# A change to a kernel

A Trainium2 kernel in raw Bass. Each change is traced through the code before it is run; then its result is given, and at the end why.

## The inputs

From the reference program:

~~~python
D_MODEL = 1024
BATCH = 1
SEQ = 512
DEPTH = 2
DEC_BATCH = 8
DEC_SEQ = 8
PAST_LEN = 4096
PAGE_SIZE = 128
POOL_WIDTH = D_MODEL // 2
POOL_WINDOWS = (2, 4, 8, 16)
POOL_GROUPS = len(POOL_WINDOWS)
POOL_GROUP_DIM = POOL_WIDTH // POOL_GROUPS
POOL_BUF = max(POOL_WINDOWS) - 1
RET_WIDTH = D_MODEL - POOL_WIDTH
RET_HEADS = 4
RET_HEAD_DIM = RET_WIDTH // RET_HEADS
RET_CHUNK = 128
ROPE_BASE = 10000.0
IN_WIDTH = POOL_WIDTH + 4 * RET_WIDTH
N_EXPERT_GROUPS = 4
EXPERTS_PER_GROUP = 4
N_EXPERTS = N_EXPERT_GROUPS * EXPERTS_PER_GROUP
EXPERT_TOP_K = 2
D_EXPERT = D_MODEL // 4
RMS_EPS = 1e-6
GN_EPS = 1e-5
kernel_name = "hybrid_pool_retention_hmoe_step"
_drawn_inputs = setup_inputs
def setup_inputs(seed: int = 0) -> dict:
    key = jax.random.key(seed)
    ks = jax.random.split(key, 20)
    f32 = jnp.float32
    nrm = lambda k, s, sc: jax.random.normal(k, s, f32) * sc
    return {
        "x_prompt": nrm(ks[0], (BATCH, SEQ, D_MODEL), 1.0),
        "x_sample": nrm(ks[1], (DEC_BATCH, DEC_SEQ, D_MODEL), 1.0),
        "cache_pool": nrm(ks[2], (DEPTH, DEC_BATCH, POOL_BUF, POOL_WIDTH), 1.0),
        "state_ret": nrm(ks[3], (DEPTH, DEC_BATCH, RET_HEADS, RET_HEAD_DIM, RET_HEAD_DIM), 0.5),
        "norm_mix": 1.0 + nrm(ks[4], (DEPTH, D_MODEL), 0.02),
        "w_in": nrm(ks[5], (DEPTH, D_MODEL, IN_WIDTH), D_MODEL ** -0.5),
        "w_pool": nrm(ks[6], (DEPTH, POOL_GROUPS, POOL_GROUP_DIM, POOL_GROUP_DIM), POOL_GROUP_DIM ** -0.5),
        "pool_scale": 1.0 + nrm(ks[7], (DEPTH, POOL_WIDTH), 0.1),
        "ret_gn": 1.0 + nrm(ks[8], (DEPTH, RET_WIDTH), 0.02),
        "w_out": nrm(ks[9], (DEPTH, D_MODEL, D_MODEL), D_MODEL ** -0.5),
        "norm_ffn": 1.0 + nrm(ks[10], (DEPTH, D_MODEL), 0.02),
        "w_router_group": nrm(ks[11], (DEPTH, D_MODEL, N_EXPERT_GROUPS), D_MODEL ** -0.5),
        "b_router_group": nrm(ks[12], (DEPTH, N_EXPERT_GROUPS), 0.01),
        "w_router_expert": nrm(ks[13], (DEPTH, D_MODEL, N_EXPERTS), D_MODEL ** -0.5),
        "b_router_expert": nrm(ks[14], (DEPTH, N_EXPERTS), 0.01),
        "w_gate": nrm(ks[15], (DEPTH, N_EXPERTS, D_MODEL, D_EXPERT), D_MODEL ** -0.5),
        "w_up": nrm(ks[16], (DEPTH, N_EXPERTS, D_MODEL, D_EXPERT), D_MODEL ** -0.5),
        "w_down": nrm(ks[17], (DEPTH, N_EXPERTS, D_EXPERT, D_MODEL), D_EXPERT ** -0.5),
        "norm_final": 1.0 + nrm(ks[18], (D_MODEL,), 0.02),
    }
def setup_inputs(seed=0):
    import zlib
    import numpy as np
    out = dict(_drawn_inputs(seed))
    spreads = {}
    factors = {'ret_gn': 3.214, 'b_router_group': 2.782, 'b_router_expert': 11.819, 'norm_final': 8.385}
    for name, (base, spread) in spreads.items():
        noise = np.random.default_rng([zlib.crc32(name.encode()), seed]).standard_normal(out[name].shape)
        drawn = base * np.exp(spread * noise) if base else spread * noise
        out[name] = __import__('jax').numpy.asarray(drawn.astype(out[name].dtype))
    for name, factor in factors.items():
        out[name] = (out[name] * factor).astype(out[name].dtype)
    return out
~~~

## The kernel

This version passes the check below. Parts that the changes do not touch are left out, as marked.

~~~python
from contextlib import ExitStack
import numpy as np
import concourse.bass as bass
from concourse import mybir
ALU = mybir.AluOpType
ACT = mybir.ActivationFunctionType
AX = mybir.AxisListType
F32 = mybir.dt.float32
F32R = mybir.dt.float32r
BF16 = mybir.dt.bfloat16
I32 = mybir.dt.int32
U32 = mybir.dt.uint32
P = 128
# ... lines 14 to 17 left out
NT = 5
# ... lines 19 to 25 left out
NE, NG, EPG = 16, 4, 4
# ... lines 27 to 49 left out
def constant_tables():
# ... lines 51 to 62 left out
        same = (i // chunk == j // chunk) & (i >= j)
        e = np.exp(-((j % chunk) + 1.0).astype(f)[:, None, :] * log_g[None, :, None])
        return np.where(same[:, None, :], e, 0).astype(f) * scale
    def row_eps(chunk):
        return EPS_GN * np.exp(-2.0 * ((p % chunk) + 1.0).astype(f)[:, None] * log_g[None])
    def kdecay(chunk):
        return np.exp((chunk - 1.0 - (p % chunk)).astype(f)[:, None] * log_g[None]) * scale
    def kdecay_sample(first):
        late = np.where(np.arange(NH) >= first, f(DECS), f(0))[None]
        return np.exp(((DECS - 1.0 - (p % DECS)).astype(f)[:, None] - late) * log_g[None]) * scale
    invc = np.zeros((NH, 16), f)
    for g, w in enumerate((2, 4, 8, 16)):
        invc[g] = 1.0 / np.minimum(w, np.arange(16) + 1)
    seq_mask = (p[:, None] // DECS == np.arange(DECB)[None]) & (p[:, None] < NSAMP)
    valid = np.ones((P, NT), f)
    valid[NSAMP:, LAST] = 0
    parts = {
        "ident": np.eye(P), "inv": np.broadcast_to(invc[None], (P, NH, 16)),
        "cos": np.cos(ang), "sin": np.sin(ang), "nsin": -np.sin(ang),
        "decay": np.stack([decay(P), decay(DECS)], 1),
        "cosT": np.concatenate([np.cos(ang)[:, :LAST]] * 2, 2).transpose(2, 1, 0),
        "sinT": np.concatenate([np.sin(ang)[:, :LAST], -np.sin(ang)[:, :LAST]], 2).transpose(2, 1, 0),
        "gneps": np.stack([row_eps(P), row_eps(DECS)], 1),
        "kdec": np.stack([kdecay(P)] + [kdecay_sample(0 if L + 1 < NL else LATE) for L in range(NL)], 1),
        "seqm": seq_mask,
        "least": np.broadcast_to(np.where(valid > 0, f(3.5), f(9))[:, :, None], (P, NT, NG)),
        "tie": np.broadcast_to(np.where(np.arange(4)[None] < np.arange(4)[:, None], np.finfo(f).tiny, f(0)), (P, 4, 4)),
        "turn": np.broadcast_to(np.arange(NT, dtype=f) * P, (P, 2 * NT, NT)),
        "nth": np.broadcast_to(np.arange(NT, dtype=f) + 1, (P, 2 * NT, NT)),
        "pair": np.stack([np.broadcast_to(p[:, None], (P, 2 * NT)), np.broadcast_to(np.arange(2 * NT) + 1, (P, 2 * NT))], 2)
        * np.tile(valid, 2)[:, :, None],
    }
    at, cols, n = {}, [], 0
    for k, a in parts.items():
        a = np.asarray(a, f).reshape(P, -1)
        at[k] = (n, n + a.shape[1])
# ... lines 99 to 105 stand in the diff
def build(nc, a, o):
    at, _, _, chunk_decay = constant_tables()
    ncst = max(v[1] for v in at.values())
    rest = (ncst - at["inv"][1]) // len(CST_AT)
    cst_cuts = [0] + [at["inv"][1] + rest * i for i in range(len(CST_AT))] + [ncst]
    ctx = ExitStack()
    with ctx:
        top = [((nc.sbuf_base + 63) // 64) * 64]
        def place(nbytes):
            off = top[0]
            top[0] += (nbytes + 31) // 32 * 32
            assert top[0] <= nc.SBUF_PARTITION_SIZE_BYTES, top[0]
            return off
        def tile(name, shape, dt=F32, off=None):
# ... lines 120 to 126 stand in the diff
        wpool = tile("wpool", [P, NH, P], off=wpool_at)
        pscale = tile("pscale", [P, NH])
        gn_at = place(4096)
        gnrow = tile("gnrow", [P, PW], off=gn_at)
        cpT = tile("cpT", [P, NH, DECB * BUF], off=gn_at + 2048)
        wr = tile("wr", [P, KC, 20])
        gcol = tile("gcol", [P, 2, NL, KC])
        rbias = tile("rbias", [P, 20])
        wring = place(4096 * SPL)
        wh = [tile(f"wh{i}", [P, PW], F32R, off=wring + 2048 * i) for i in range(SPL)]
        wl = [tile(f"wl{i}", [P, PW], F32R, off=wring + 2048 * (SPL + i)) for i in range(SPL)]
        e0 = place(24 * 1024)
        shared = place(48 * 1024)
        slot_at = [e0, shared, shared + 24 * 1024]
        wgu = [tile(f"wgu{s}", [P, KC, 2 * F], off=slot_at[s]) for s in range(3)]
        wdn = [tile(f"wdn{s}", [P, 2, D], off=slot_at[s] + 16 * 1024) for s in range(3)]
        gul = [tile(f"gul{s}", [P, KC, 2 * F], F32R, off=slot_at[s]) for s in range(3)]
        dnl = [tile(f"dnl{s}", [P, 2, D], F32R, off=slot_at[s] + 16 * 1024) for s in range(3)]
        z = tile("z", [P, NT, 4, PW], off=shared)
        x_in = tile("x_in", [P, KC, SEQ + NSAMP], off=shared)
        raw = [tile(f"raw{i}", [P, PW], off=shared + 40 * 1024 + 2048 * i) for i in range(RAW)]
        region = place(40 * 1024)
        hT = tile("hT", [P, KC, TOK], F32R, off=region)
        lT = tile("lT", [P, KC, TOK], F32R, off=region + 20 * 1024)
        xT = tile("xT", [P, KC, TOK], off=region)
        hg = [tile(f"hg{i}", [P, D], off=region + 4096 * i) for i in range(3)]
        y = [tile(f"y{i}", [P, D], off=region + 4096 * (3 + i)) for i in range(3)]
        hgTh = tile("hgTh", [P, KC, P], F32R, off=region + 4096 * 6)
        hgTl = tile("hgTl", [P, KC, P], F32R, off=region + 4096 * 7)
        act = tile("act", [P, F], off=region + 4096 * 9)
        actTh = tile("actTh", [P, 2, P], F32R, off=region + 4096 * 9 + 1024)
        actTl = tile("actTl", [P, 2, P], F32R, off=region + 4096 * 9 + 2048)
        endTh = tile("endTh", [P, 2, P], F32R, off=region + 4096)
        endTl = tile("endTl", [P, 2, P], F32R, off=region + 4096 + 1024)
        pidx = tile("pidx", [P, NT * NE], U32, off=region + 4096 * 9 + 3072)
        tidx = tile("tidx", [P, NT * NE], U32, off=region + 4096 * 9 + 3072 + 320)
        tmpf = tile("tmpf", [P, NT * NE], off=region + 4096 * 9 + 3072 + 640)
# ... lines 164 to 170 stand in the diff
        named = tile("named", [P, 2 * NT, 2 * NE], off=tab + 5760)
        turn1 = tile("turn1", [P, 2 * NT], off=tab + 7104)
        in_turn = tile("in_turn", [P, 2 * NT], off=tab + 7168)
        reached = tile("reached", [P, 2 * NT, NT], off=tab + 7232)
        hotturn = tile("hotturn", [P, 2 * NT, NT], off=tab + 7456)
        small_tab = tile("small_tab", [P, NT * NE], off=tab + 7680)
        hgT = tile("hgT", [P, KC, P], off=region + 4096 * 6)
        actT = tile("actT", [P, 2, P], off=region + 4096 * 9 + 1024)
        back = [tile(f"back{i}", [P, D], off=shared + 4096 * i) for i in range(2 * NT)]
        r12 = place(12 * 1024)
        eh = [tile(f"eh{i}", [P, 2 * PW], F32R, off=wring + 4096 * i if i < 4 else r12 + 4096 * (i - 4)) for i in range(6)]
        gdiag = tile("gdiag", [P, 2, 2, P], off=wring + 8 * 1024)
        unat = tile("unat", [P, NT, PW], off=r12)
        uT_at = place(4 * UW)
        def heads_tile(name, off):
            return tile(name, [P, NH, P], off=off)
        qT, kT = heads_tile("qT", r12), heads_tile("kT", r12 + 2048)
        scT = [heads_tile("scT0", r12 + 6144), heads_tile("scT1", gn_at + 2048)]
        kd = [heads_tile("kd0", r12 + 8192), heads_tile("kd1", e0 + 20 * 1024)]
        rt = [r12 + 8192]
        def route(name, shape, dt=F32):
            off = rt[0]
            rt[0] += (int(np.prod(shape[1:])) * (2 if dt == BF16 else 4) + 31) // 32 * 32
            assert rt[0] <= r12 + 12 * 1024
            return tile(name, shape, dt, off)
        lg = route("lg", [P, NT, 20])
        gd = route("gd", [P, NT, 4])
        gds = route("gds", [P, NT, 4])
# ... lines 199 to 205 stand in the diff
        padded = route("padded", [P, NT, EPG + NE], BF16)
        of_two = route("of_two", [P, NT, EPG + NE], BF16)
        of_four = route("of_four", [P, NT, NE], BF16)
        taken = padded[:, :, EPG:]
        picked = route("picked", [P, 2, NT, NE])
        small = route("small", [P, 16, NT])
        pgate = tile("pgate", [P, 2, NT])
        gate_end = tile("gate_end", [P, 1])
        shut = tile("shut", [P, 1])
        gidx = tile("gidx", [P, 1], U32)
        sidx = tile("sidx", [P, 1], U32)
        most_f = tile("most_f", [P, 1])
        most = tile("most", [P, 1], I32)
        ss = tile("ss", [P, NT])
        ss2 = tile("ss2", [P, NT])
        ssb = tile("ssb", [P, NT])
        rms = tile("rms", [P, NT])
        rstd = tile("rstd", [P, NT])
        bnst = tile("bnst", [P, NH, 6])
        mv = tile("mv", [P, NH, 2])
        gnrt = tile("gnrt", [P, NH])
        gnrs = tile("gnrs", [P, NH])
        gnv = tile("gnv", [P, NH])
        msq = tile("msq", [P, NT])
        eps = tile("eps", [P, 2])
        warm = tile("warm", [P, 3])
        still = tile("still", [P, P], BF16)
        s0_at = [place(4096) for i in range(2)]
        s0 = [tile(f"s0{h}", [P, DECB, P], off=(s0_at + [region + 20 * 1024, region + 24 * 1024])[h]) for h in range(NH)]
        s0_end = [tile(f"s0_end{h}", [P, DECB, P], off=s0_at[h]) for h in range(LATE)]
        kv_end = tile("kv_end", [P, 2 * LATE, P], off=region + 32 * 1024)
        s_out = [s0[2], tile("s_out3", [P, DECB, P], off=region + 32 * 1024)]
        kd_late = tile("kd_late", [P, NH - LATE, P], off=wpool_at)
        st = tile("st", [P, NH, P])
        d_at = place(4 * (TOK + 16 + 2 * UW))
# ... lines 241 to 263 left out
        ps = [twin[i // 2][:, i % 2, :] for i in range(8)]
# ... lines 265 to 272 left out
        dn_ld = [[sem(f"dn_ld{s}_{k}") for k in range(2)] for s in range(3)]
        gu3_ld = [sem(f"gu3_ld{h}") for h in range(2)]; dn3_ld = [sem(f"dn3_ld{k}") for k in range(2)]
        gat = [sem(f"gat{i}") for i in range(3)]
        early_ld = [sem("early_ld0"), sem("early_ld1")]
        xn_st = sem("xn_st"); upool_st = sem("upool_st"); st_st = sem("st_st")
        s0_st = sem("s0_st"); late_st = sem("late_st"); y_sc = [sem(f"y_sc{i}") for i in range(3)]
        out_st = sem("out_st")
        ready0 = sem("ready0"); still_set = sem("still_set"); sq_done = sem("sq_done"); rms_done = sem("rms_done"); xn_done = sem("xn_done")
        tr_done = sem("tr_done"); hi_done = sem("hi_done"); lo_done = sem("lo_done")
        whi = sem("whi"); wlo = sem("wlo"); wpe = sem("wpe"); zmm = sem("zmm")
        zfree = [sem(f"zfree{i}") for i in range(ZB)]
        xmm = sem("xmm"); xw = sem("xw"); xw_part = sem("xw_part"); z_part = sem("z_part"); z_sum = sem("z_sum"); sg_done = sem("sg_done")
        ut_done = sem("ut_done"); uT_done = sem("uT_done"); win_done = sem("win_done"); d_done = sem("d_done")
        yp_done = sem("yp_done"); phi = sem("phi"); plo = sem("plo")
        rope = sem("rope"); kd_done = sem("kd_done"); qk_tr = sem("qk_tr"); qk_ev = sem("qk_ev")
        sc_mm = sem("sc_mm"); sc_ev = sem("sc_ev"); o_mm = sem("o_mm"); kv_mm = sem("kv_mm");         st_ready = sem("st_ready"); o_ev = sem("o_ev"); o_back = sem("o_back"); gn_st = sem("gn_st"); gn_rt = sem("gn_rt")
        gn_free = sem("gn_free"); on_done = sem("on_done"); on_tr = sem("on_tr"); ohi = sem("ohi"); olo = sem("olo")
        vb_done = sem("vb_done"); skv_mm = sem("skv_mm"); s_new = sem("s_new"); s_late = sem("s_late")
        names_p = sem("names_p"); names_b = sem("names_b"); rstd_done = sem("rstd_done"); lg_mm = sem("lg_mm"); exp_out = sem("exp_out")
        xg_done = sem("xg_done")
        taken_done = sem("taken_done"); pos_mm = sem("pos_mm")
        tab_ready = sem("tab_ready"); tab_mm = sem("tab_mm"); tidx_done = sem("tidx_done"); most_done = sem("most_done")
        ghi = sem("ghi"); glo = sem("glo"); gpe = sem("gpe")
        dhi = sem("dhi"); dlo = sem("dlo"); dpe = sem("dpe")
        t_mm = sem("t_mm"); hg_hi = sem("hg_hi"); hg_lo = sem("hg_lo"); silu_done = sem("silu_done")
        act_done = sem("act_done"); at_mm = sem("at_mm"); at_hi = sem("at_hi"); at_lo = sem("at_lo")
        yA = sem("yA"); yV = sem("yV")
        comb = sem("comb"); gdiag_done = sem("gdiag_done"); sum_mm = sem("sum_mm")
        ov = [{k: sem(f"ov{L}_{k}") for k in ("ld", "g", "t", "h", "gu", "s", "a", "at", "aT", "d", "y", "sc")}
              for L in range(NL)]
        dve_chain = sem("dve_chain"); pool_chain = sem("pool_chain")
        def c(name, *shape):
            v = cst[:, at[name][0]:at[name][1]]
            if len(shape) == 1:
                return v.rearrange("p (a b) -> p a b", a=shape[0])
            if len(shape) == 2:
# ... lines 309 to 316 stand in the diff
        def heads(ap):
            return ap.rearrange("p (h d) -> p h d", h=NH)
        def q_turned(h, t):
            return qT[:, h, 0:NSAMP] if t == LAST else z[:, h, OFFS["q"], t * P:(t + 1) * P]
        def keys_there(L, t):
            return (NT + 1) * L + (NT + 1 if t == LAST else t + 1)
        def over(ap, n, dim=1):
            v = ap.unsqueeze(dim)
            shape = list(v.shape)
            shape[dim] = n
            return v.to_broadcast(shape)
        ZUSES = [len(range(b, 5 * NT, ZB)) for b in range(ZB)]
        EUSES = [len(range(s, NE, 3)) for s in range(3)]
        HI_LAST, LO_LAST = slice(SEQ, SEQ + NSAMP), slice(SEQ + NSAMP, TOK)
        def hi_cols(t):
            return HI_LAST if t == LAST else slice(t * P, (t + 1) * P)
        def lo_part(hi, lo, t):
            return (hi, LO_LAST) if t == LAST else (lo, slice(t * P, (t + 1) * P))
        def tokens(t):
            return NSAMP if t == LAST else P
        def term(t, k):
            return back[NT * k + t]
        def end_loads(L):
            return 64 * (L + 1) + (48 if L + 1 == NL else 0)
        def raw_there(eng, L, s):
            S = W_STEPS * L + s
            firsts = len(range(S % RAW, min(S + 1, KC), RAW))
            eng.wait_ge(raw_ld[S % RAW], 16 * (S // RAW + 1 + firsts))
        def mix_hi_done(L):
            return 15 * L - 2
        def mix_lo_done(L):
            return 15 * L - 1
        def ffn_hi_done(L):
            return 15 * L + KC
        def ffn_lo_done(L):
            return 15 * L + KC + 1
# ... lines 353 to 452 left out
        def _(sp):
# ... lines 454 to 532 left out
            def load_cst(i):
                cols = slice(cst_cuts[i], cst_cuts[i + 1])
                sp.dma_start(cst[:, cols], a["cst"][:, cols]).then_inc(cst_ld if i else small_ld, 16)
            def first_loads(s):
# ... lines 537 to 547 left out
                if s == CST_AT[-1] + 1:
                    late_tables(0)
                    sp.dma_start(tri[:, :], a["tri"]).then_inc(cst_ld, 16)
# ... lines 551 to 648 left out
        def _(pool):
            chain = [0]
            def link(ins):
                chain[0] += 1
                ins.then_inc(pool_chain, 1)
                pool.wait_ge(pool_chain, chain[0])
# ... lines 655 to 657 left out
            def rotate(L, t, qk):
# ... lines 659 to 661 left out
                cosb = cs.unsqueeze(1).unsqueeze(1).to_broadcast([P, NH, 2, HALF])
                pool.tensor_tensor(ropA[:, :, :, :], v, cosb, ALU.mult)
                pool.tensor_tensor(ropB[:, :, 0, :], v[:, :, 1, :], over(ns, NH), ALU.mult)
                link(pool.tensor_tensor(ropB[:, :, 1, :], v[:, :, 0, :], over(sn, NH), ALU.mult))
                last = pool.tensor_tensor(v, ropA[:, :, :, :], ropB[:, :, :, :], ALU.add)
# ... lines 667 to 671 left out
            def rotate_turned(L, h):
# ... lines 673 to 678 left out
                link(pool.tensor_tensor(v, turnA[:, :], turnB[:, :], ALU.add))
            def window(L, g):
# ... lines 681 to 684 left out
                for r in range(g + 1):
# ... lines 686 to 688 left out
                    pool.tensor_tensor(dst[:, lo:UW], src[:, lo:UW], src[:, lo - n:UW - n], ALU.add).then_inc(win_done, 1)
# ... lines 690 to 710 left out
            for L in range(NL):
# ... lines 712 to 736 left out
                for h in range(LATE, NH):
# ... lines 738 to 742 left out
                    pool.tensor_tensor(vb[h][:, :, :], over(zq(LAST, "v")[:, h * P:(h + 1) * P], DECB),
                                       c("seqm").unsqueeze(2).to_broadcast([P, DECB, P]), ALU.mult).then_inc(vb_done, 1)
                pool.wait_ge(gain_ld, 64 * L + 16)
                for half in range(2):
                    cols = slice(512 * half, 512 * half + 512)
# ... lines 748 to 757 left out
                pool.tensor_tensor(name_b[:, :, :, :], over(both[:, :, :, :].rearrange("p k t e -> p (k t) e"), 2, 2), blocks, ALU.mult).then_inc(names_b, 1)
# ... lines 759 to 802 left out
        def _(sc):
# ... lines 804 to 818 left out
            def ffn_square(L, t, half):
# ... lines 820 to 822 left out
                cols = slice(512 * half, 512 * half + 512)
# ... lines 824 to 845 left out
            def gate_diagonals():
                sc.wait_ge(gain_ld, end_loads(NL - 1))
                for j, t in enumerate(BY_PE):
                    for k in range(2):
                        if t == LAST:
                            rows = slice(NSAMP * k, NSAMP * k + NSAMP)
# ... lines 852 to 893 left out
            def gu_hi(L, e, s, n, pairs=range(4)):
                X = NE * L + e
                for p in pairs:
# ... lines 897 to 901 left out
                    if not first(e) and not (second(e) and p < 2):
                        sc.wait_ge(gpe, X * 4 + (p - 3))
                    sc.activation(gu_split(e, p)[:, :], gu_pair(wgu, wgu3, e, s, p), ACT.Copy).then_inc(ghi, 1)
            def dn_hi(L, e, s, n, ks=range(2)):
                X = NE * L + e
                for k in ks:
                    sc.wait_ge((dn3_ld if ahead(e) else dn_ld[s])[k], loaded(L, e, s, n) * 16)
                    if final(e):
                        sc.wait_ge(gpe, X * 4 + (k + 1))
                    elif first(e):
                        sc.wait_ge(gpe, (X + 1) * 4 + (k + 1))
                    else:
                        sc.wait_ge(dpe, X * 2 + (k - 1))
                    sc.activation(dn_split(e, k)[:, :], dn_chunk(wdn, wdn3, e, s, k), ACT.Copy).then_inc(dhi, 1)
            def rows_hi(L, e, halves=range(2)):
                for half in halves:
                    ks = slice(4 * half, 4 * half + 4)
                    if first(e) and half == 0:
                        sc.wait_ge(t_mm, rows_turned(L, e, 0) - 1)
                        sc.activation(hgTh[:, 0:2, :], ps[3][:, 0:2 * P].rearrange("p (k c) -> p k c", k=2), ACT.Copy).then_inc(hg_hi, 1)
                        ks = slice(2, 4)
# ... lines 923 to 937 left out
            def expert(L, e, s, n):
                X = NE * L + e
# ... lines 940 to 945 left out
                sc.wait_ge(gpe, X * 4 + 4)
# ... lines 947 to 954 left out
                sc.wait_ge(at_mm, X + 1)
# ... lines 956 to 1156 left out
        def _(pe):
# ... lines 1158 to 1179 left out
            def idle_turns(bank, n):
                for _ in range(n):
                    pe.matmul(ps[bank][:, :], still[:, :], over(still[:, :], 4), start=True, stop=True)
# ... lines 1183 to 1200 left out
            def expert(L, e, s, n):
                X = NE * L + e
                early = isinstance(e, int) and e < 2
                if early:
                    early_gu(L, e, s)
                    if not first(e):
                        pe.wait_ge(act_done, X)
                        act_t().then_inc(at_mm, 1)
                else:
                    pe.wait_ge(act_done, X)
                for p in range(2 if early else 0, 4):
# ... lines 1212 to 1214 left out
                    if p % 2 == 0:
                        pe.wait_ge(hg_lo, X * 2 + (p // 2 + 1))
                    pe.wait_ge(glo, X * 4 + (p + 1))
                    for k in (2 * p, 2 * p + 1):
                        half = slice((k % 2) * PW, (k % 2 + 1) * PW)
# ... lines 1220 to 1226 left out
                if final(e):
                    down(L, e - 1, (s + 2) % 3, 0)
                    pe.wait_ge(act_done, X + 1)
# ... lines 1230 to 1236 left out
                pe.wait_ge(act_done, X + 1)
                act_t().then_inc(at_mm, 1)
            def early_gu(L, e, s):
                X = NE * L + e
# ... lines 1241 to 1244 left out
                for k in range(4):
                    if first(e) and k == 2:
                        pe.wait_ge(hg_hi, rows_split(L, e, 0))
                    pe.wait_ge(glo, X * 4 + (k // 2 + 1))
                    pe.matmul(gu_bank(e)[:, :], hgTh[:, k, :], gu_split(e, k // 2)[:, (k % 2) * PW:(k % 2 + 1) * PW], start=(k == 0), stop=False)
                    pe.matmul(gu_bank(e)[:, :], hgTh[:, k, :], gu_half(gul, gul3, e, s, 0)[:, k, :], start=False, stop=False)
                pe.wait_ge(hg_lo, X * 2 + 1)
# ... lines 1252 to 1255 left out
            def down(L, e, s, k):
                X = NE * L + e
                if k == 0:
                    pe.wait_ge(at_lo, X + 1)
                    if not first(e) and not final(e):
                        pe.wait_ge(yA, X)
                        pe.wait_ge(yV, X)
                pe.wait_ge(dlo, X * 2 + (k + 1))
                for m in range(2):
                    cols = slice(m * 512, (m + 1) * 512)
# ... lines 1266 to 1268 left out
            def win_mm(L, s, t):
# ... lines 1270 to 1274 left out
                if g == 1 and t < LAST:
                    own = slice(t * P, (t + 1) * P)
# ... lines 1277 to 1454 left out
            for L in range(NL):
# ... lines 1456 to 1513 left out
                        back(L)
                        on_t(pe, L, 0)
                        on_t(pe, L, 1)
                    if i == 6:
                        on_t(pe, L, 2)
                        on_t(pe, L, 3)
                    if i == 7:
                        on_t(pe, L, LAST)
                for t in range(NT):
                    for i in range(2 * KC - SPL, 2 * KC - 2):
                        wout_mm(L, i, t)
                    if t >= 2:
                        logits(L, t - 2, range(0, 4))
                    wout_mm(L, 2 * KC - 2, t)
                    wout_mm(L, 2 * KC - 1, t)
                    if t in (2, 3):
                        logits(L, t - 2, range(4, KC))
                    if t:
                        ffn_rows(L, t - 1)
                logits(L, 2, range(4, KC))
                idle_turns(3, 1)
                ffn_rows(L, LAST)
                logits(L, 3, range(4))
                idle_turns(3, 1)
                logits(L, 3, range(4, KC))
                idle_turns(3, 1)
                logits(L, LAST)
                late_old(L, 2, 0)
                idle_turns(3, 2)
                pe.wait_ge(taken_done, 2 * L + 1)
                for u in range(NT):
                    pe.matmul(ps[1][:, u * NE:(NT + 1) * NE], tri[:, P:2 * P], over(taken[:, u, :], NT + 1 - u), start=(u == 0), stop=False)
                for u in range(NT):
                    last = pe.matmul(ps[1][:, u * NE:(u + 1) * NE], tri[:, 0:P], taken[:, u, :], start=False, stop=(u == NT - 1))
                last.then_inc(pos_mm, 1)
                late_new(L, 2, 0)
# ... lines 1550 to 1558 stand in the diff
                for h, n in LATE_STEPS[1:]:
                    late_old(L, h, n)
                    late_new(L, h, n)
                idle_turns(3, 1)
                pe.wait_ge(gat[0], 16 * used(L, 0, 0))
                rows_t(0, t_mm, pair=True)
                experts(pe, lambda e, s, n: expert(L, e, s, n))
                for k in range(2):
                    down(L, NE - 1, (NE - 1) % 3, k)
                idle_turns(0, 4)
                v = ov[L]
                pe.wait_ge(most_done, L + 1)
                n = pe.value_load(most[0:1, 0:1], min_val=0, max_val=2 * TOK)
                with pe.If(n > P):
                    pe.wait_ge(yA, NE * (L + 1))
                    pe.wait_ge(yV, NE * (L + 1))
                    pe.wait_ge(v["a"], 1)
                    for i in range(2 * NT):
                        last = pe.matmul(ps[2][:, 0:NT * 2 * NE], atslot[:, i, :], spread[:, i, :], start=(i == 0), stop=(i == 2 * NT - 1))
                    last.then_inc(v["t"], 1)
                    with pe.Fori(1, (NT - 1) * NE + 1) as i:
                        pe.wait_ge(v["g"], 16 * i)
                        rows_t(0, v["t"])
                        pe.wait_ge(v["h"], 2 * i)
                        pe.wait_ge(v["ld"], 32 * i)
                        for k in range(KC):
                            last = pe.matmul(ps[0][:, :], hgT[:, k, :], wgu[0][:, k, :], start=(k == 0), stop=(k == KC - 1))
                        last.then_inc(v["gu"], 1)
                        pe.wait_ge(v["a"], i + 2)
                        act_t().then_inc(v["at"], 1)
                        pe.wait_ge(v["aT"], i)
                        for m in range(2):
                            for k in range(2):
                                last = pe.matmul(ps[3 + m][:, :], actT[:, k, :], wdn[0][:, k, m * 512:(m + 1) * 512], start=(k == 0), stop=(k == 1))
                        last.then_inc(v["d"], 1)
                        pe.wait_ge(v["y"], i)
# ... lines 1595 to 1616 left out
            gated_rows(LAST, 0, True)
        def o_lo(ve, L, t):
            ve.wait_ge(ohi, NT * L + t + 1)
            low, cols = lo_part(hT, lT, t)
            ve.tensor_tensor(low[:, NH:KC, cols], heads(ps[B_ON[t % 2]][:, :])[:, :, 0:tokens(t)], hT[:, NH:KC, hi_cols(t)].bitcast(F32),
                             ALU.subtract).then_inc(olo, 1)
        def x_add(ve, L, n, t):
            m = NT * n + t
            half = (1, 0, 1)[n]
            ve.wait_ge(xmm, 15 * L + m + 1)
            v = x[0:tokens(t), t, half * 512:(half + 1) * 512]
            if t == LAST:
                ve.tensor_tensor(v, v, ps[B_W[m]][NSAMP:P, :], ALU.add).then_inc(xw_part, 1)
                ve.wait_ge(xw_part, 3 * L + n + 1)
            ve.tensor_tensor(v, v, ps[B_W[m]][0:tokens(t), :], ALU.add).then_inc(xw, 1)
        def routing(ve, L, link, gu_lo, rank_tiles):
            def col(i):
                return small[:, i, :]
            def wide(ap, n):
                return ap.unsqueeze(2).to_broadcast([P, NT, n])
            G = lg[:, :, 0:4]
            link(rank_tiles(L, slice(3, NT)))
            link(ve.tensor_tensor(ohg[:, :, :], rank[:, :, 0:4], c("least", NT), ALU.is_ge))
            group = ohg[:, :, :].unsqueeze(3).to_broadcast([P, NT, NG, EPG])
            place_in_group = rank[:, :, 4:20].rearrange("p t (g j) -> p t g j", g=NG)
            ve.scalar_tensor_tensor(out=taken.rearrange("p t (g j) -> p t g j", g=NG), in0=place_in_group, scalar=2.5, in1=group,
                                    op0=ALU.is_ge, op1=ALU.mult).then_inc(taken_done, 1)
            ve.wait_ge(taken_done, 2 * L + 1)
            link(ve.tensor_tensor(of_two[:, :, EPG:], taken, padded[:, :, EPG - 1:EPG - 1 + NE], ALU.add))
            link(ve.tensor_tensor(of_four[:, :, :], of_two[:, :, EPG:], of_two[:, :, EPG - 2:EPG - 2 + NE], ALU.add))
            for k in range(2):
                last = ve.scalar_tensor_tensor(out=both[:, k, :, :], in0=of_four[:, :, :], scalar=1.0 + k, in1=taken,
                                               op0=ALU.is_equal, op1=ALU.mult)
            last.then_inc(taken_done, 1)
            ve.wait_ge(taken_done, 2 * L + 2)
# ... lines 1652 to 1665 stand in the diff
                                        float(NO_ROW), None, ALU.add)
            last.then_inc(tidx_done, 1)
            ve.tensor_tensor(gd[:, :, :], G, wide(col(0), 4), ALU.subtract)
            link(ve.tensor_tensor(picked[:, :, :, :], both[:, :, :, :], over(lg[:, :, 4:20], 2), ALU.mult))
            link(ve.tensor_reduce(small[:, 1:3, :].rearrange("p k t -> p (k t)"), by_pick, AX.X, ALU.add))
            link(ve.tensor_tensor(col(3), col(1), col(2), ALU.max))
            link(ve.tensor_tensor(small[:, 1:3, :], small[:, 1:3, :], over(col(3), 2), ALU.subtract))
            ve.tensor_tensor(small[:, 4:6, :], small[:, 1:3, :], over(rstd[:, :], 2), ALU.mult)
            ve.tensor_tensor(gds[:, :, :], gd[:, :, :], wide(rstd[:, :], 4), ALU.mult)
            ve.tensor_copy(most[:, :], most_f[:, :]).then_inc(most_done, 1)
            ve.wait_ge(exp_out, 2 * L + 2)
            ve.tensor_reduce(col(8), gex[:, :, :], AX.X, ALU.add)
            link(ve.tensor_tensor(col(9), col(6), col(7), ALU.add))
            link(ve.tensor_tensor(col(10), col(8), col(9), ALU.mult))
            link(ve.reciprocal(col(11), col(10)))
            link(ve.tensor_tensor(pgate[:, :, :], small[:, 6:8, :], over(col(11), 2), ALU.mult))
            gu_lo(L, 0, 0, range(3))
        def later_turns(ve, v):
            def link(ins):
                ve.drain()
            one = both[:, :, :, :].rearrange("p k t e -> p (k t) e")
            link(ve.tensor_tensor(named[:, :, :].rearrange("p i (w e) -> p i w e", w=2), over(one, 2, 2),
                                  c("pair", 2 * NT).unsqueeze(3).to_broadcast([P, 2 * NT, 2, NE]), ALU.mult))
            link(ve.tensor_tensor(reached[:, :, :], place_of[:, :].unsqueeze(2).to_broadcast([P, 2 * NT, NT]), c("turn", 2 * NT), ALU.is_ge))
            link(ve.tensor_reduce(turn1[:, :], reached[:, :, :], AX.X, ALU.add))
# ... lines 1691 to 1697 stand in the diff
            ve.wait_ge(v["t"], 1)
            byslot = ps[2][:, 0:NT * 2 * NE].rearrange("p (j w e) -> p j w e", j=NT, w=2)
            rows = tmpf[:, :].rearrange("p (j e) -> p j e", j=NT)
            empty = small_tab[:, :].rearrange("p (j e) -> p j e", j=NT)
            ve.tensor_scalar(empty, byslot[:, :, 1, :], 0.0, OUT_OF_RANGE, ALU.is_equal, ALU.mult)
            link(ve.tensor_copy(rows, byslot[:, :, 0, :]))
            link(ve.scalar_tensor_tensor(out=rows, in0=byslot[:, :, 1, :], scalar=float(P), in1=rows, op0=ALU.mult, op1=ALU.add))
            link(ve.scalar_tensor_tensor(out=rows, in0=rows, scalar=-float(P), in1=empty, op0=ALU.add, op1=ALU.add))
            for turn in range(NT):
                one_turn = slice(turn * NE, (turn + 1) * NE)
                ve.tensor_copy(pidx[:, one_turn].rearrange("p (j g) -> p g j", g=NG), tmpf[:, one_turn].rearrange("p (g j) -> p g j", g=NG))
            link(ve.tensor_scalar(small_tab[:, :], tmpf[:, :], float(TOK), -float(TOK), ALU.is_ge, ALU.mult))
            for turn in range(NT):
                one_turn = slice(turn * NE, (turn + 1) * NE)
                last = ve.tensor_tensor(tidx[:, one_turn].rearrange("p (j g) -> p g j", g=NG), small_tab[:, one_turn].rearrange("p (g j) -> p g j", g=NG),
                                        tmpf[:, one_turn].rearrange("p (g j) -> p g j", g=NG), ALU.add)
            last.then_inc(v["a"], 1)
        @block.vector
        def _(ve):
            chain = [0]
            def link(ins):
                chain[0] += 1
                ins.then_inc(dve_chain, 1)
                ve.wait_ge(dve_chain, chain[0])
            def mix_lo(L, t, halves=range(2)):
                for half in halves:
                    i = 2 * t + half
                    ve.wait_ge(hi_done, mix_hi_done(L) + i + 1)
                    ks = slice(4 * half, 4 * half + 4)
                    low, cols = lo_part(hT, lT, t)
                    ve.tensor_tensor(low[:, ks, cols], tr_bank(0, i).rearrange("p (k c) -> p k c", k=4)[:, :, 0:tokens(t)],
                                     hT[:, ks, hi_cols(t)].bitcast(F32), ALU.subtract).then_inc(lo_done, 1)
            def first_lo(k):
                if k:
                    ve.wait_ge(hi_done, k + 1)
# ... lines 1733 to 1758 left out
            def bias_scale(L, tiles):
                n = tiles.stop - tiles.start
                return ve.tensor_tensor(brms[:, tiles, :], over(rbias[:, :], n), rms[:, tiles].unsqueeze(2).to_broadcast([P, n, 20]), ALU.mult)
            def rank_tiles(L, tiles):
                n = tiles.stop - tiles.start
                ve.wait_ge(lg_mm, 3 * L + (1 if tiles.stop < NT else 2))
                if tiles.stop < NT:
                    last = ve.tensor_tensor(lg[:, tiles, :], ps[0][:, 0:20 * n].rearrange("p (t n) -> p t n", n=20), brms[:, tiles, :], ALU.add)
                else:
                    ve.tensor_tensor(lg[:, 3, :], ps[1][:, 0:20], brms[:, 3, :], ALU.add)
                    ve.wait_ge(lg_mm, 3 * L + 3)
                    last = ve.tensor_tensor(lg[0:NSAMP, LAST, :], ps[7][0:NSAMP, 0:20], brms[0:NSAMP, LAST, :], ALU.add)
                link(last)
                by_four = lg[:, tiles, :].rearrange("p t (r a) -> p (t r) a", a=4)
                rows = slice(5 * tiles.start, 5 * tiles.stop)
                wide = [P, 5 * n, 4, 4]
                link(ve.tensor_tensor(duel[:, rows, :, :], by_four.unsqueeze(3).to_broadcast(wide), over(by_four, 4, 2), ALU.subtract))
                link(ve.tensor_tensor(duel[:, rows, :, :], duel[:, rows, :, :], over(c("tie", 4), 5 * n), ALU.is_ge))
                return ve.tensor_reduce(rank[:, tiles, :].rearrange("p t (r a) -> p (t r) a", a=4), duel[:, rows, :, :], AX.X, ALU.add)
# ... lines 1778 to 1798 left out
            def gu_lo(L, e, s, pairs=range(4)):
                for p in pairs:
# ... lines 1801 to 1806 left out
            def rows_lo(L, e):
                for half in range(2):
                    ks = slice(4 * half, 4 * half + 4)
                    if first(e) and half == 0:
# ... lines 1811 to 1813 left out
                        ks = slice(2, 4)
# ... lines 1815 to 1824 left out
            def expert(L, e, s, n):
                X = NE * L + e
# ... lines 1827 to 1833 left out
                ve.wait_ge(silu_done, X + 1)
# ... lines 1835 to 1842 left out
                ve.wait_ge(at_hi, X + 1)
# ... lines 1844 to 1862 left out
            def z_last(L, g):
# ... lines 1864 to 1866 left out
                ve.scalar_tensor_tensor(out=dst, in0=ps[m % ZB][NSAMP:P, :], scalar=rstd[0:NSAMP, LAST:NT], in1=dst,
                                        op0=ALU.mult, op1=ALU.add).then_inc(zfree[m % ZB] if g < 4 else z_sum, 1)
# ... lines 1869 to 1889 left out
            def first_term(L, t):
                n = tokens(t)
                return ve.scalar_tensor_tensor(out=back[t][0:n, :], in0=back[t][0:n, :], scalar=pgate[0:n, 0, t:t + 1], in1=x[0:n, t, :],
                                               op0=ALU.mult, op1=ALU.add)
# ... lines 1894 to 1896 left out
            def late_sum(L, t, first_done, cols=slice(0, D)):
# ... lines 1898 to 1900 left out
                ve.scalar_tensor_tensor(out=x[0:n, t, cols], in0=term(t, 1)[0:n, cols], scalar=pgate[0:n, 1, t:t + 1], in1=back[t][0:n, cols],
                                        op0=ALU.mult, op1=ALU.add).then_inc(comb, 1)
# ... lines 1903 to 1908 left out
            def group_stats(L, t):
# ... lines 1910 to 1919 left out
                ve.scalar_tensor_tensor(out=gnv[:, :], in0=c("gneps", 2)[:, int(t == LAST), :], scalar=msq[:, t:t + 1], in1=mv[:, :, 1],
                                        op0=ALU.mult, op1=ALU.add).then_inc(gn_st, 1)
            def state(L, t):
# ... lines 1923 to 1925 left out
                for h in range(NH):
                    if t == 0:
                        last = ve.tensor_copy(st[:, h, :], ps[B_KV][:, h * P:(h + 1) * P])
                    else:
                        last = ve.scalar_tensor_tensor(out=st[:, h, :], in0=st[:, h, :], scalar=float(chunk_decay[0][h]),
                                                       in1=ps[B_KV][:, h * P:(h + 1) * P], op0=ALU.mult, op1=ALU.add)
# ... lines 1932 to 1945 left out
            def sample_state(L, h):
                ve.wait_ge(skv_mm, 6 * L + 4 + h + 1)
                for n in range(2):
                    v = s0_end[h][:, 4 * n:4 * n + 4, :]
                    last = ve.scalar_tensor_tensor(out=v, in0=v, scalar=float(chunk_decay[1][h]),
                                                   in1=ps[B_END[L][h][n]][:, :].rearrange("p (b e) -> p b e", b=4), op0=ALU.mult, op1=ALU.add)
                last.then_inc(s_new, 1)
            ve.wait_ge(ready0, 4)
            for L in range(NL):
                if L:
# ... lines 1956 to 1960 left out
                    for half in range(2):
                        late_sum(L - 1, 0, 1, slice(512 * half, 512 * half + 512))
# ... lines 1963 to 2039 left out
                ve.tensor_tensor(wr[:, :, :], wr[:, :, :], gcol[:, 1, L, :].unsqueeze(2).to_broadcast([P, KC, 20]), ALU.mult)
# ... lines 2041 to 2054 left out
                link(bias_scale(L, slice(0, 3)))
                ffn_rows(L, LAST)
                rank_tiles(L, slice(0, 3))
                ffn_scale(L, LAST)
                link(bias_scale(L, slice(3, NT)))
# ... lines 2060 to 2090 left out
def kernel(**inputs):
# ... lines 2092 to 2096 left out
    _, cst, tri, _ = constant_tables()
    host = {k: np.ascontiguousarray(inputs[k]) for k in _INS}
    host.update(cst=cst, tri=tri.astype(ml_dtypes.bfloat16))
    in_turn = [g * EPG + j for j in range(EPG) for g in range(NG)]
    for k in ("w_gate", "w_up", "w_down"):
        host[k] = np.ascontiguousarray(host[k][:, in_turn])
# ... lines 2103 to 2105 left out
    rows = np.concatenate([host["x_prompt"].reshape(SEQ, D), host["x_sample"].reshape(NSAMP, D)])
# ... lines 2107 to 2111 left out
    router = np.concatenate([host.pop("w_router_group"), host.pop("w_router_expert")], axis=2)
    host["w_router"] = np.ascontiguousarray(router.reshape(NL, KC, P, 20).transpose(0, 2, 1, 3))
    host["b_router"] = np.concatenate([host.pop("b_router_group"), host.pop("b_router_expert")], axis=1)
    host["state_ret"] = np.ascontiguousarray(host["state_ret"].transpose(0, 2, 3, 1, 4))
    host["gate_up"] = np.ascontiguousarray(np.concatenate(by_row, axis=4))
# ... lines 2117 to 2126 left out
~~~

## The check

Each version is built for the chip and then run in the instruction-level simulator with its race detector on. The run must end, and the outputs must be finite and agree with the reference within bounds. A version can fail by a data race, a semaphore race, a deadlock, NaN or inf, wrong values, a read of memory that it has not written, or a refusal by the build. The simulator fills memory that was never written with NaN and refuses most reads of bytes that still belong to an earlier tile.

## Change 1, to the kernel above

~~~diff
--- before.py
+++ after.py
@@ -99,7 +99,7 @@
         n += a.shape[1]
         cols.append(a)
     block = np.stack([P * (np.arange(2 * NT) % NT) - NO_ROW, P * np.arange(2 * NT) - NO_ROW], 1)
-    tri = np.concatenate([-1.0 * (p[:, None] >= p[None, :]), np.ones((P, P)), np.tile(np.repeat(p, 2), (P, 1)),
+    tri = np.concatenate([-1.0 * (p[:, None] >= p[None, :]), np.ones((P, P)), np.tile(p, (P, 1)),
                           np.tile(np.repeat(block.reshape(-1), NE), (P, 1))], 1)
     chunk = np.exp(f(P) * log_g), np.exp(f(DECS) * log_g)
     return at, np.concatenate(cols, 1).astype(f), tri.astype(f), chunk
@@ -120,7 +120,7 @@
             size = int(np.prod(shape[1:])) * (2 if dt == BF16 else 4)
             return nc.alloc_sbuf_tensor_at(name, shape, dt, offset=place(size) if off is None else off)
         cst = tile("cst", [P, ncst])
-        tri = tile("tri", [P, 4 * P + 4 * NT * NE], BF16)
+        tri = tile("tri", [P, 3 * P + 4 * NT * NE], BF16)
         x = tile("x", [P, NT, D])
         gain = tile("gain", [P, D])
         wpool_at = place(2048)
@@ -164,7 +164,7 @@
         rowidx = tile("rowidx", [P, 2, NE], U32)
         tab = region + 4096 * 3
         atslot = tile("atslot", [P, 2 * NT, P], BF16, off=tab)
-        slot_of = tile("slot_of", [P, NT, P, 2], BF16, off=tab)
+        slot_of = tile("slot_of", [P, 2 * NT, P], BF16, off=tab)
         name_p = tile("name_p", [P, 2 * NT, NE], BF16, off=tab + 2560)
         name_b = tile("name_b", [P, 2 * NT, 2, NE], BF16, off=tab + 2560 + 320)
         spread = tile("spread", [P, 2 * NT, NT * 2 * NE], BF16, off=tab + 2560)
@@ -199,7 +199,6 @@
         brms = route("brms", [P, NT, 20])
         place_of = route("place_of", [P, 2 * NT])
         gex = route("gex", [P, NT, 4])
-        place_b = route("place_b", [P, NT, 2], BF16)
         ohg = route("ohg", [P, NT, 4])
         rank = route("rank", [P, NT, 20])
         both = route("both", [P, 2, NT, NE], BF16)
@@ -309,8 +308,8 @@
                 return v.rearrange("p (a b c) -> p a b c", a=shape[0], b=shape[1])
             return v
         ident = c("ident")
-        slots = tri[:, 2 * P:4 * P].rearrange("p (s i) -> p s i", i=2)
-        blocks = tri[:, 4 * P:].rearrange("p (i w e) -> p i w e", i=2 * NT, w=2)
+        slots = tri[:, 2 * P:3 * P]
+        blocks = tri[:, 3 * P:].rearrange("p (i w e) -> p i w e", i=2 * NT, w=2)
         OFFS = {"q": 0, "k": 1, "v": 2, "g": 3}
         def zq(t, name):
             return z[:, t, OFFS[name], :]
@@ -1550,9 +1549,8 @@
                 pe.wait_ge(names_p, L + 1)
                 pe.wait_ge(names_b, 2 * L + 1)
                 for i in range(2 * NT):
-                    if i in (0, 6):
-                        pe.wait_ge(tab_ready, 2 * L + (i == 6) + 1)
-                    hot = slot_of[:, i // 2, :, i % 2]
+                    pe.wait_ge(tab_ready, 2 * NT * L + i + 1)
+                    hot = slot_of[:, i, :]
                     pe.matmul(ps[2][:, 0:2 * NE], hot, over(name_p[:, i, :], 2), start=(i == 0), stop=False)
                     last = pe.matmul(ps[2][:, 0:2 * NE], hot, name_b[:, i, :, :], start=False, stop=(i == 2 * NT - 1))
                 last.then_inc(tab_mm, 1)
@@ -1652,14 +1650,11 @@
             ve.wait_ge(pos_mm, L + 1)
             link(ve.tensor_tensor(picked[:, :, :, :], both[:, :, :, :], over(ps[1][:, 0:NT * NE].rearrange("p (t e) -> p t e", t=NT), 2), ALU.mult))
             by_pick = picked[:, :, :, :].rearrange("p k t e -> p (k t) e")
-            with nc.allow_low_precision(reason="whole numbers: exact below 256, and none above 127 comes below 128"):
-                link(ve.tensor_reduce(place_b[:, :, :].rearrange("p i j -> p (i j)"), by_pick, AX.X, ALU.add))
-            for pairs in (slice(0, 3), slice(3, NT)):
-                n = pairs.stop - pairs.start
-                ve.tensor_tensor(slot_of[:, pairs, :, :], over(slots, n), over(place_b[:, pairs, :], P, 2), ALU.is_equal).then_inc(tab_ready, 1)
+            link(ve.tensor_reduce(place_of[:, :], by_pick, AX.X, ALU.add))
+            for i in range(2 * NT):
+                ve.tensor_scalar(slot_of[:, i, :], slots, place_of[:, i:i + 1], None, ALU.is_equal).then_inc(tab_ready, 1)
             ve.tensor_reduce(col(0), G, AX.X, ALU.max)
-            ve.tensor_reduce(most_f[:, :], ps[1][:, NT * NE:(NT + 1) * NE], AX.X, ALU.max)
-            link(ve.tensor_reduce(place_of[:, :], by_pick, AX.X, ALU.add))
+            link(ve.tensor_reduce(most_f[:, :], ps[1][:, NT * NE:(NT + 1) * NE], AX.X, ALU.max))
             ve.wait_ge(tab_mm, L + 1)
             for w in range(2):
                 last = ve.tensor_scalar(rowidx[:, w, :].rearrange("p (j g) -> p g j", g=NG), ps[2][:, w * NE:(w + 1) * NE].rearrange("p (g j) -> p g j", g=NG),
@@ -1691,7 +1686,7 @@
             link(ve.tensor_scalar(in_turn[:, :], turn1[:, :], -float(P), float(P), ALU.mult, ALU.add))
             link(ve.tensor_tensor(in_turn[:, :], in_turn[:, :], place_of[:, :], ALU.add))
             link(ve.tensor_tensor(hotturn[:, :, :], turn1[:, :].unsqueeze(2).to_broadcast([P, 2 * NT, NT]), c("nth", 2 * NT), ALU.is_equal))
-            ve.tensor_tensor(atslot[:, :, :], over(slots[:, :, 0], 2 * NT), in_turn[:, :].unsqueeze(2).to_broadcast([P, 2 * NT, P]), ALU.is_equal)
+            ve.tensor_tensor(atslot[:, :, :], over(slots, 2 * NT), in_turn[:, :].unsqueeze(2).to_broadcast([P, 2 * NT, P]), ALU.is_equal)
             ve.tensor_tensor(spread[:, :, :].rearrange("p i (j w) -> p i j w", j=NT),
                              hotturn[:, :, :].unsqueeze(3).to_broadcast([P, 2 * NT, NT, 2 * NE]), over(named[:, :, :], NT, 2),
                              ALU.mult).then_inc(v["a"], 1)
~~~

### Trace

1. The hunks, in order.
 - `constant_tables`: the third part of `tri` becomes `np.tile(p, (P, 1))`, 128 columns instead of 256.
 - Tile `tri`: `4 * P + 4 * NT * NE` becomes `3 * P + 4 * NT * NE`, 832 to 704 BF16 columns.
 - `slot_of`: `[P, NT, P, 2]` becomes `[P, 2 * NT, P]` at `tab`.
 - Route list: `place_b` goes, so later route tiles move.
 - Views: `slots` is columns 256:384, and `blocks` starts at 384.
 - PE: ten waits on `tab_ready`, with `hot = slot_of[:, i, :]`, into `ps[2]`.
 - Vector: `place_of` is reduced first in F32, ten `tensor_scalar` writes follow, and `most_f` now carries the link.
 - `later_turns`: `over(slots, 2 * NT)` replaces `over(slots[:, :, 0], 2 * NT)`.

2. Table widths. The host columns are 128 (triangle), 128 (ones), 128 (`p`), then `block` with 2*NT*2 = 20 values repeated NE = 16 times, 320. The sum is 704, and the tile holds 384 + 320 = 704. `blocks` as `(i w e)` with i = 10, w = 2 gives e = 16. The load `sp.dma_start(tri[:, :], a["tri"])` takes its size from both. The declaration of the DRAM side is left out; the host array itself comes from `constant_tables`. The values 0..127 are exact in BF16. The uses `tri[:, 0:P]` and `tri[:, P:2 * P]` keep their columns.

3. Shift of later SBUF tiles. `tri` shrinks from 1664 to 1408 bytes, both multiples of 32, so everything placed after it moves down by 256 bytes with unchanged alignment. Space falls, so the allocator has no new reason to refuse.

4. `slot_of` bytes. Old: 5*128*2*2 = 2560. New: 10*128*2 = 2560. `name_p` begins at `tab + 2560`, so the neighbour is untouched. Slice i = 0 covers bytes 0..255, i = 5 covers 1280..1535, i = 9 covers 2304..2559. The earlier owner of `tab` is the same byte range as before.

5. Route offsets, from r12+8192: `lg` 0..416, `gd` to 512, `gds` to 608, `brms` to 1024, `place_of` to 1088, `gex` to 1184. Formerly `place_b` took 1184..1216; then `ohg` ended at 1312, `rank` at 1728, `both` at 2048, and `padded` began at 2048. Now `ohg` is 1184..1280, `rank` ends at 1696, `both` at 2016, and `padded` is 2016..2240. `of_two` is 2240..2464, `of_four` ends at 2624, `picked` at 3264, `small` at 3584, under 4096.

6. Does the move bring new overlap? `kd0` is r12+8192..10240 and `unat` is r12..10240, so both end at route offset 2048. `padded` used to start exactly there and now shares 32 bytes. Those are the last 8 floats of `kd0[:, 3, :]`. The shared part of `padded` is tile t = 0: columns 0..3 (bytes 2016..2024) are the zero border and `taken` starts at 2024.

7. Who fills the border? `taken = padded[:, :, EPG:]` is rewritten by `routing`, but `padded[:, :, EPG - 1:EPG - 1 + NE]` reads column 3, which the printed routing does not write. Its fill is in omitted lines. If it is done once before the loop, the key-decay values of layer 0 replace the zero in column 3 of t = 0; then the simulator refuses the read of that column, or `of_two`, `of_four` and the `ALU.is_equal` tests with 1.0 and 2.0 go wrong, and tile 0 loses its picks. If it is done per layer after the `kd0` and `unat` uses, the zeros stand. The printed lines do not decide it. `of_two`, whose border columns 2 and 3 are also read, stays past 2048.

8. Ordering of the overlapped bytes inside routing: `taken` is written after the logits of `rank_tiles`, which already write `lg` into the first bytes of `kd0` under the same waits. `rank` and `both` likewise lay inside `kd0` before. A late `kd0` reader would therefore need to miss `lg` but hit `padded`; the wait on `lg_mm` follows all of PE's mixer work, since PE issues the `wout_mm` and `logits` matmuls later than the key products.

9. New vector stretch. `link(ve.tensor_reduce(place_of[:, :], by_pick, ...))` completes through `dve_chain` before the first `tensor_scalar`. That closes the danger the Trainium skill's VectorE page describes, a [P, 1] scalar read stale on the same engine. `place_of[:, i:i + 1]` is F32, the stream is BF16 in SBUF, the output BF16 in SBUF: legal for `tensor_scalar`, with one scalar and `None` for the second. All start at partition 0.

10. Values. `place_of` column k*NT+t matches `both` flattened as `(k t)`. The old `slot_of[:, i // 2, :, i % 2]` flattens `(i j)` to the same i, and `name_p[:, i, :]` keeps that index. Whole numbers up to a few hundred are exact in F32, so 128 or more matches no slot. Rounding formerly kept this property too; the one-hot is identical. No reduction into BF16 remains here, so dropping `allow_low_precision` leaves nothing for that check.

11. Counts. Vector increments `tab_ready` ten times per layer. PE waits 2*NT*L + i + 1: L = 0 gives 1 at i = 0, 6 at i = 5, 10 at i = 9; L = 1 gives 11, 16, 20. Each value is met by the in-order completion of exactly the write that produced slice i. No other printed wait names `tab_ready`. Slices in flight are disjoint, so PE reading i while vector writes i + 1 is sound.

12. PE operands. `hot` is [128, 128] BF16 with unit step; `over(name_p[:, i, :], 2)` gives 32 columns and `name_b[:, i, :, :]` 32 more. Start at i = 0 and stop at i = 9 remain. Vector meanwhile reads `ps[1]`, a different bank from `ps[2]`, so no collision arises.

13. Moved reduction. `most_f` is now linked, and `tensor_copy(most[:, :], most_f[:, :])` comes later. `col(0)` is issued before that link as before and is read after `ve.wait_ge(tab_mm, L + 1)`. `place_of` for `later_turns` is written earlier than before and nothing printed overwrites it. Its former per-layer writer also followed the last layer's reader in vector program order.

14. `later_turns`: `over(slots, 2 * NT)` is [P, 10, 128] holding 0..127, the same numbers that `slots[:, :, 0]` gave, beside `in_turn` broadcast to the same shape.

15. Weighing. Table, view, semaphore and operand changes agree everywhere printed. The riskiest access is column 3 of `padded` for t = 0, now inside the tail of `kd0`; no printed line closes it. If its border is zeroed only once, a refused read of these bytes or wrong values come first. The rest closes, most importantly through the link on `place_of`. The forecast is a pass, with that layout shift as the main reservation.

Verdict before the run: it passes the check (chance of passing: 62 in 100).

### Result

The version passed the check.

## Why change 1 passed

A near version failed with a data race:

~~~text
RaceCondition: Single-core race (core 0)
READ(small_155) without proper synchronization with prior op WRITE(small_155) which is DVE instruction #282, but this READ is only synchronized with DVE instructions through #281.
Prior Instruction I-8586 : DVE TensorReduce out=[dt.float32@small_155_set:[[80, 128], [1, 5]]] in=[dt.float32@lg_142_set:[[100, 128], [20, 5], [1, 4]]] op=AluOpType.max axis=AxisListType.X 
Current Instruction I-8591 : DVE TensorTensor out=[dt.float32@gd_143_set:[[20, 128], [1, 20]]] in=[dt.float32@lg_142_set:[[100, 128], [20, 5], [1, 4]], dt.float32@small_155_set:[[80, 128], [1, 5], [0, 4]]] op=AluOpType.subtract 
~~~

From that version to this one:

~~~diff
--- before.py
+++ after.py
@@ -1655,5 +1655,5 @@
                 ve.tensor_scalar(slot_of[:, i, :], slots, place_of[:, i:i + 1], None, ALU.is_equal).then_inc(tab_ready, 1)
             ve.tensor_reduce(col(0), G, AX.X, ALU.max)
-            ve.tensor_reduce(most_f[:, :], ps[1][:, NT * NE:(NT + 1) * NE], AX.X, ALU.max)
+            link(ve.tensor_reduce(most_f[:, :], ps[1][:, NT * NE:(NT + 1) * NE], AX.X, ALU.max))
             ve.wait_ge(tab_mm, L + 1)
             for w in range(2):
~~~

The most fragile place is `col(0)`, written by `ve.tensor_reduce(col(0), G, AX.X, ALU.max)` and read by `ve.tensor_tensor(gd[:, :, :], G, wide(col(0), 4), ALU.subtract)`. The reduce carries no increment. The line that keeps it right is `link(ve.tensor_reduce(most_f[:, :], ...))`. It is issued after that reduce on the same engine, and its `dve_chain` wait proves both complete.

The near version lacks only this link. Its message names the `max` reduce into `small_155`, instruction #282, and the `subtract` into `gd_143`, synchronised only through #281. The remaining wait, `ve.wait_ge(tab_mm, L + 1)`, reaches back through PE to the tenth `tab_ready` increment. That is likely #281, the last `slot_of` write just before the reduce.

In the kernel before the change, `link(ve.tensor_reduce(place_of[:, :], by_pick, AX.X, ALU.add))` stood after both reduces and covered them. The change moved it ahead of them, so the new link has to replace it.

The rule is that program order on the Vector engine does not make a read after write safe. The VectorE page of the Trainium skill states this, and the message applies it. What the near version would compute on a chip was not run.

The trace in hindsight. The forecast was right. Step 13 touched the deciding place: `col(0)` is issued before the link and read after it. It did not say that the `tab_mm` wait alone falls short, and step 15 credited "the link on `place_of`", which precedes the `col(0)` write and cannot cover it.

Step 8 is false in "follows all of PE's mixer work": `late_old(L, 2, 0)` is issued after `logits(L, LAST)`. Its conclusion also rests on left-out readers of `kd0`.

The offsets in steps 6 and 7 recount correctly: `padded` now starts at route offset 2016, 32 bytes inside `kd0`. Step 7 overstates the harm in "tile 0 loses its picks": a wrong column 3 of t = 0 enters only the first expert column of `of_two`, and from there the columns of experts 0 and 2 in `of_four`, so only picks of those two experts could be lost or changed. The zeroing of its border is left out. The pass settles that doubt for the simulated run, not for the chip.

To carry over. For read after write: when a linked Vector instruction is moved ahead of unlinked ones, list every unlinked write it used to cover and find a later completion wait or an explicit drain before each reader. A wait routed through another engine covers only Vector work up to the increment that engine waited on.
